# A change to a kernel

A Trainium2 kernel in raw Bass. Each change is traced through the code before it is run; then its result is given, and at the end why.

## The inputs

From the reference program:

~~~python
D_MODEL = 2048
BATCH = 1
SEQ = 256
DEPTH = 1
CHUNK = 64
HEAD_DIM = 64
N_Q_HEADS = 16
N_KV_HEADS = 4
Q_PER_KV = N_Q_HEADS // N_KV_HEADS
ATTN_WINDOW = 128
WIN_CHUNKS = ATTN_WINDOW // CHUNK
ATTN_WIDTH = N_Q_HEADS * HEAD_DIM
KV_WIDTH = N_KV_HEADS * HEAD_DIM
SGU_BLOCK = 128
SGU_GROUPS = 8
SGU_GROUP_DIM = 128
SGU_WIDTH = SGU_GROUPS * SGU_GROUP_DIM
SGU_OFFSET = ATTN_WIDTH + 2 * KV_WIDTH
IN_WIDTH = SGU_OFFSET + 2 * SGU_WIDTH
N_BRANCHES = 2
N_GROUPS = 4
EXPERTS_PER_GROUP = 8
N_EXPERTS = N_GROUPS * EXPERTS_PER_GROUP
TOP_K_IN_GROUP = 2
EXPERT_FF = 256
NORM_EPS = 1e-6
NEG_INF = -1e30
kernel_name = "hybrid_swa_sink_sgu_hmoe_block"
_drawn_inputs = setup_inputs
def setup_inputs(seed: int = 0) -> dict:
    key = jax.random.key(seed)
    ks = jax.random.split(key, 24)
    f32 = jnp.float32
    L, D = DEPTH, D_MODEL
    def nrm(k, shape, scale):
        return jax.random.normal(k, shape, f32) * scale
    return {
        "x": nrm(ks[0], (BATCH, SEQ, D), 1.0),
        "norm_mix_g": 1.0 + nrm(ks[1], (L, D), 0.02),
        "w_in": nrm(ks[2], (L, D, IN_WIDTH), D ** -0.5),
        "b_in": nrm(ks[3], (L, IN_WIDTH), 0.01),
        "attn_sinks": nrm(ks[4], (L, N_Q_HEADS), 0.5),
        "norm_v_g": 1.0 + nrm(ks[5], (L, SGU_WIDTH), 0.02),
        "w_spatial": nrm(ks[6], (L, SGU_GROUPS, SGU_BLOCK, SGU_BLOCK), SGU_BLOCK ** -0.5),
        "b_spatial": 1.0 + nrm(ks[7], (L, SGU_GROUPS, SGU_BLOCK), 0.1),
        "w_gate": nrm(ks[8], (L, D, N_BRANCHES * D), D ** -0.5),
        "b_gate": nrm(ks[9], (L, N_BRANCHES * D), 0.01),
        "w_branch_a": nrm(ks[10], (L, ATTN_WIDTH, D), ATTN_WIDTH ** -0.5),
        "w_branch_b": nrm(ks[11], (L, SGU_WIDTH, D), SGU_WIDTH ** -0.5),
        "w_out": nrm(ks[12], (L, D, D), D ** -0.5),
        "norm_ffn_g": 1.0 + nrm(ks[13], (L, D), 0.02),
        "w_router_group": nrm(ks[14], (L, D, N_GROUPS), D ** -0.5),
        "b_router_group": nrm(ks[15], (L, N_GROUPS), 0.01),
        "w_router_expert": nrm(ks[16], (L, D, N_EXPERTS), D ** -0.5),
        "b_router_expert": nrm(ks[17], (L, N_EXPERTS), 0.01),
        "w_e_gate": nrm(ks[18], (L, N_EXPERTS, D, EXPERT_FF), D ** -0.5),
        "w_e_up": nrm(ks[19], (L, N_EXPERTS, D, EXPERT_FF), D ** -0.5),
        "w_e_down": nrm(ks[20], (L, N_EXPERTS, EXPERT_FF, D), EXPERT_FF ** -0.5),
        "norm_final_g": 1.0 + nrm(ks[21], (D,), 0.02),
    }
def setup_inputs(seed=0):
    import zlib
    import numpy as np
    out = dict(_drawn_inputs(seed))
    spreads = {}
    factors = {'attn_sinks': 8.0,
     'b_gate': 7.261,
     'b_router_group': 43.125,
     'norm_final_g': 7.633,
     'b_in': 3.54,
     'norm_v_g': 3.661,
     'b_router_expert': 3.764}
    for name, (base, spread) in spreads.items():
        noise = np.random.default_rng([zlib.crc32(name.encode()), seed]).standard_normal(out[name].shape)
        drawn = base * np.exp(spread * noise) if base else spread * noise
        out[name] = __import__('jax').numpy.asarray(drawn.astype(out[name].dtype))
    for name, factor in factors.items():
        out[name] = (out[name] * factor).astype(out[name].dtype)
    return out
~~~

## The kernel

This version passes the check below. Parts that the changes do not touch are left out, as marked.

~~~python
from contextlib import ExitStack
import concourse.bass as bass
from concourse import mybir
F32 = mybir.dt.float32
F32R = mybir.dt.float32r
I32 = mybir.dt.int32
U32 = mybir.dt.uint32
ALU = mybir.AluOpType
ACT = mybir.ActivationFunctionType
AX_X = mybir.AxisListType.X
P = 128
KB = 1024
CHUNK, HEAD, Q_PER_KV = 64, 64, 4
COLS = 512
PIECE = 2048
ROUND = 4
EPS = 1e-6
DENSE_RAW, DENSE_PARTS = 4, 2
EXP_RAW, EXP_PARTS = 6, 3
LOWEST = -3.0e38
class Chain:
    def __init__(self, eng, sem, base=0):
        self.eng, self.sem, self.base, self.n = eng, sem, base, 0
# ... lines 24 to 31 left out
def build_trunk(nc, a, out):
    T, D = a["x"].shape[1], a["x"].shape[2]
    TT, KT = T // P, D // P
# ... lines 35 to 43 left out
    NG = a["w_router_group"].shape[2]
# ... lines 45 to 49 left out
    NC = D // COLS
    C_ROUND0 = A1 + A2
    D_ROUND0 = C_ROUND0 + 3 * NC
    DENSE = ROUND * (D_ROUND0 + NC)
# ... lines 54 to 56 left out
    with ExitStack() as ctx:
# ... lines 58 to 60 left out
        def at(name, kb, shape, dt=F32):
            nbytes = 4
            for n in shape[1:]:
                nbytes *= n
            assert kb * KB + nbytes <= room, name
            return nc.alloc_sbuf_tensor_at(name, shape, dt, offset=base + int(kb * KB))
        def sem(name):
            return ctx.enter_context(nc.semaphore(name))
        bank = [ctx.enter_context(nc.psum_tensor(f"bank{i}", [P, COLS], F32)) for i in range(8)]
        resid = at("resid", 0, [P, TT, D])
# ... lines 71 to 75 left out
        whi = at("whi", 16, [P, EXP_PARTS, PIECE], F32R)
        wlo = at("wlo", 40, [P, EXP_PARTS, PIECE], F32R)
        actT_hi = at("actT_hi", 64, [P, KT, T], F32R)
        actT_lo = at("actT_lo", 80, [P, KT, T], F32R)
        x2_hi = actT_hi[:].rearrange("p k t -> p (k t)").rearrange("p (t d) -> p t d", t=TT)
        x2_lo = actT_lo[:].rearrange("p k t -> p (k t)").rearrange("p (t d) -> p t d", t=TT)
# ... lines 82 to 86 left out
        y_out = at("y_out", 96, [P, TT, D])
        xraw = at("xraw", 128, [P, EXP_RAW, PIECE])
        x0 = at("x0", 128, [P, TT, D])
        xs0 = at("xs0", 144, [P, 4 * TT, KT // 4, P])
        g_rows = at("g_rows", 160, [2 * KT, P])
        sq0 = at("sq0", 168, [P, D])
        proj = at("proj", 128, [P, TT, IN_W])
        merged = at("merged", 128, [P, TT, D])
        sga = at("sga", 144, [P, TT, COLS])
        sgb = at("sgb", 148, [P, TT, COLS])
        gyb = at("gyb", 152, [P, TT, COLS])
# ... lines 98 to 102 left out
        s_act = at("s_act", 176, [P, FF])
        hid = at("hid", 177, [P, FF])
        hT_hi = at("hT_hi", 178, [P, 2, P], F32R)
        hT_lo = at("hT_lo", 179, [P, 2, P], F32R)
        sel = at("sel", 180, [P, TT, P], F32R)
        selT = at("selT", 181, [P, T], F32R)
        sq2 = at("sq2", 180, [P, D])
        hg = [at("hg0", 32, [P, D]), at("hg1", 56, [P, D])]
        h_chunk = at("h_chunk", 176, [P, TT, COLS])
        hT = at("hT", 182, [P, COLS // P, T])
        sq_h = at("sq_h", 186, [P, COLS])
        bias_a = at("bias_a", 188, [P, COLS])
        bias_b = at("bias_b", 190, [P, COLS])
        ident = at("ident", 192, [P, P])
        ident_r = at("ident_r", 192.5, [P, P], F32R)
        before = at("before", 193, [P, P])
# ... lines 119 to 124 left out
        gbig = at("gbig", 196.875, [P, D])
# ... lines 126 to 134 left out
        ssq = small("ssq", [P, 4 * TT])
        ms = small("ms", [P, 4 * TT])
        rstd = small("rstd", [P, 4 * TT])
        gT = small("gT", [P, 2 * KT])
        credit = small("credit", [P, 16])
# ... lines 140 to 151 left out
        def rsmall(name, shape, dt=F32):
            t = small(name, shape, dt)
            assert small_at[0] <= 192, name
            return t
        small_at[0] = 188.25
# ... lines 157 to 162 stand in the diff
        gif = rsmall("gif", [P, TT, 8])
        ngm = rsmall("ngm", [P, TT])
        gexp = rsmall("gexp", [P, TT, NG])
        gsum = rsmall("gsum", [P, TT])
        gval = rsmall("gval", [P, TT])
        goh = rsmall("goh", [P, TT, NG])
        own = rsmall("own", [P, TT, NG, EPG])
        inl = rsmall("inl", [P, TT, EPG])
        em8 = rsmall("em8", [P, TT, 8])
        ei8 = rsmall("ei8", [P, TT, 8], U32)
        eif = rsmall("eif", [P, TT, 8])
        ed = rsmall("ed", [P, TT])
        ee = rsmall("ee", [P, TT])
        es1 = rsmall("es1", [P, TT])
        ew0 = rsmall("ew0", [P, TT])
        ew1 = rsmall("ew1", [P, TT])
        ca = rsmall("ca", [P, TT, EPG + 2])
        cb = rsmall("cb", [P, TT, EPG])
# ... lines 181 to 197 left out
        xraw_in = [sem(f"xraw_in{s}") for s in range(EXP_RAW)]
        bias_a_in, bias_b_in = sem("bias_a_in"), sem("bias_b_in")
        resid_in, g2_in, wr_in, br_in, gf_in = (sem(n) for n in ("resid_in", "g2_in", "wr_in", "br_in", "gf_in"))
        out_done = sem("out_done")
        hi_made, lo_made, piece_used = sem("hi_made"), sem("lo_made"), sem("piece_used")
        consts, ident_r_made, small_made = sem("consts"), sem("ident_r_made"), sem("small_made")
        ssq_made, mean_made, ms_made, rstd_made = (sem(n) for n in ("ssq_made", "mean_made", "ms_made", "rstd_made"))
# ... lines 205 to 222 left out
        x2_hi_made, x2_lo_made, lg_full = sem("x2_hi_made"), sem("x2_lo_made"), sem("lg_full")
# ... lines 224 to 226 left out
        cw_full = sem("cw_full")
        xg_full, xg_hi_made, xg_lo_made = sem("xg_full"), sem("xg_hi_made"), sem("xg_lo_made")
        silu_made, hid_made = sem("silu_made"), sem("hid_made")
# ... lines 230 to 236 stand in the diff
        def await_used(eng, n):
            eng.wait_ge(piece_used, n + (DENSE_PARTS + 1))
        def await_chunk(eng, t, full, n, last_piece):
            if t == 0:
                eng.wait_ge(full, n + 1)
            else:
                await_used(eng, last_piece)
# ... lines 244 to 248 left out
        out_v = out.rearrange("b (t p) d -> p (b t) d", p=P)
        def chunked(w):
            return w[0].rearrange("(k p) (c n) -> p k c n", p=P, n=COLS)
        w_in_v, w_gate_v, w_out_v = chunked(a["w_in"]), chunked(a["w_gate"]), chunked(a["w_out"])
        w_a_v, w_b_v = chunked(a["w_branch_a"]), chunked(a["w_branch_b"])
        b_in_v = a["b_in"].rearrange("a (c n) -> a c n", n=COLS)
# ... lines 255 to 261 left out
        def _(sp):
            def load_piece(r, k, view, kt, c):
                sp.wait_ge(lo_made, ROUND * r + k + 1)
# ... lines 265 to 267 left out
            def load_round(r, views):
                for k, (view, kt, c) in enumerate(views):
                    load_piece(r, k, view, kt, c)
            def full(view, c):
                return [(view, 4 * k, c) for k in range(4)]
# ... lines 273 to 278 left out
            for t in range(TT):
                for h in range(2):
                    cols = slice(h * D // 2, (h + 1) * D // 2)
                    sp.dma_start(x0[:, t, cols], x_v[:, t, cols]).then_inc(x_in[2 * t + h], 16)
# ... lines 283 to 303 left out
            for t in range(TT):
                sp.dma_start(resid[:, t, :], x_v[:, t, :]).then_inc(resid_in, 16)
            sp.wait_ge(yaT_lo_made, NKV)
            sp.dma_start(gbig[:], wide(a["norm_ffn_g"])).then_inc(g2_in, 16)
# ... lines 308 to 311 left out
            def load_expert(i, e, m, kind, k):
                s, use = m % EXP_RAW, PER_G // EXP_RAW * i + m // EXP_RAW
                if kind == "gu":
                    for h, view in enumerate((wg_v, wu_v)):
                        sp.dma_start(xraw[:, s, h * KB:(h + 1) * KB].rearrange("p (k f) -> p k f", f=FF),
                                     view[e, :, 4 * k:4 * k + 4, :]).then_inc(xraw_in[s], 16)
                else:
                    for h in range(2):
                        sp.dma_start(xraw[:, s, h * KB:(h + 1) * KB],
# ... lines 321 to 335 stand in the diff
                        load_expert(0, 1, m, "gu", m - 4)
            sp.wait_ge(hg_made, TT * NC)
            sp.dma_start(gbig[:], wide(a["norm_final_g"].rearrange("(a n) -> a n", a=1))).then_inc(gf_in, 16)
# ... lines 339 to 345 left out
            def load_at(i, e, j, q, kind, k):
                s = (4 + q) % EXP_RAW
                if kind == "gu":
                    for h, view in enumerate((wg_v, wu_v)):
                        sp.dma_start(xraw[:, s, h * KB:(h + 1) * KB].rearrange("p (k f) -> p k f", f=FF),
                                     view[e, :, 4 * k:4 * k + 4, :]).then_inc(xraw_in[s], 16)
                else:
                    for h in range(2):
                        sp.dma_start(xraw[:, s, h * KB:(h + 1) * KB],
                                     wd_v[e, :, k, h * KB:(h + 1) * KB]).then_inc(xraw_in[s], 16)
# ... lines 356 to 372 left out
            sp.wait_ge(ctl_made, 1)
            more = sp.value_load(ctl[0:1, 0:1], min_val=0, max_val=1)
# ... lines 375 to 384 stand in the diff
            pool.memset(ident[:], 0.0).then_inc(pool_order, 1)
            pool.memset(before[:], 1.0).then_inc(pool_order, 1)
# ... lines 387 to 396 left out
            pool.memset(credit[:, 15:16], 0.0).then_inc(consts, 1)
            def permuted(tile, chunk):
                return tile.rearrange("t (k p) -> t k p", p=P)[:, :, bass.ds(chunk * (COLS // KT), COLS // KT)]
            pool.wait_ge(g2_in, 16)
            with pool.Fori(0, NC) as n:
                for t in range(TT):
                    pool.wait_ge(acc_free, 2 * (A1 + A2 + NC) + 2 + 2 * n + t + 1)
                    cols = bass.ds(n * COLS, COLS)
# ... lines 405 to 413 stand in the diff
                act.wait_ge(arrived, 32 * use + 32)
                return act.activation(whi[:, slot, :], src, ACT.Copy)
            def dense_hi(r, k):
                act.wait_ge(piece_used, ROUND * r + k + 1)
                make_hi(k % DENSE_PARTS, raw_in[k], r, raw[:, k, :]).then_inc(hi_made, 1)
            def sum_squares(n, src, junk):
                act.activation(junk, src, ACT.Square, accum_out=ssq[:, n:n + 1]).then_inc(ssq_made, 1)
            def root(n):
                act.wait_ge(ms_made, n + 1)
                act.activation(rstd[:, n:n + 1], ms[:, n:n + 1], ACT.Sqrt).then_inc(rstd_made, 1)
            for u in range(8):
# ... lines 425 to 427 left out
                t, k4 = divmod(u, 4)
                act.activation(actT_hi[:, 4 * k4:4 * k4 + 4, t * P:(t + 1) * P], xs0[:, u, :, :],
                               ACT.Copy).then_inc(xT_hi_made, 1)
            act.activation(ident_r[:], ident[:], ACT.Copy).then_inc(ident_r_made, 1)
            dense_hi(0, 1)
            for t in range(TT):
                if t:
                    act.wait_ge(ssq_made, t)
# ... lines 436 to 443 left out
            def evac_heads(g):
# ... lines 445 to 453 left out
                act.activation(yaT_hi[:, bass.ds(2 * g, 2), :], yat[:], ACT.Copy).then_inc(yaT_hi_made, 1)
            def attention_a(g, r, first):
# ... lines 456 to 461 left out
                act.activation(qkv[:, :, 0:4 * HEAD], proj[:, :, bass.ds(4 * HEAD * g, 4 * HEAD)],
                               ACT.Copy).then_inc(qkv_made, 1)
                act.activation(qkv[:, :, 4 * HEAD:5 * HEAD], proj[:, :, bass.ds(HEAD * g + K_OFF, HEAD)],
                               ACT.Copy).then_inc(qkv_made, 1)
                act.activation(qkv[:, :, 5 * HEAD:6 * HEAD], proj[:, :, bass.ds(HEAD * g + V_OFF, HEAD)],
                               ACT.Copy).then_inc(qkv_made, 1)
                act.wait_ge(qkT_full, 3 * g + 3)
                for t in range(TT):
                    act.activation(qT[:, 2 * t:2 * t + 2, :, :].rearrange("p c h q -> p h c q"),
                                   bank[2 + t][0:HEAD, :].rearrange("p (h c q) -> p h c q", h=4, c=2),
                                   ACT.Copy).then_inc(qkT_made, 1)
                act.activation(kT[:], bank[4][0:HEAD, 0:T], ACT.Copy).then_inc(qkT_made, 1)
                dense_hi(r, 2)
                dense_hi(r, 3)
                for b in range(2):
                    act.wait_ge(max_made, 2 * g + b + 1)
                    for tile in range(4):
                        w = CHUNK if b == 0 and tile < 2 else P
                        act.activation(prob[b][:, tile, 0:w], bank[5 + b][:, tile * P:tile * P + w], ACT.Exp,
                                       bias=nmx[:, b, tile:tile + 1], scale=SCALE,
                                       accum_out=rsum[:, b, tile:tile + 1]).then_inc(a_att, 1)
# ... lines 483 to 486 left out
            def merged_hi(chunks):
                for u in range(2 * chunks.start, 2 * chunks.stop):
                    act.wait_ge(mT_full, u + 1)
                    n, t = divmod(u, TT)
                    act.activation(actT_hi[:, 4 * n:4 * n + 4, t * P:(t + 1) * P],
                                   bank[u][:].rearrange("p (k t) -> p k t", k=4), ACT.Copy).then_inc(mT_hi_made, 1)
            def rounds_c(n, r, first, last=False):
# ... lines 494 to 497 left out
                if first:
# ... lines 499 to 502 left out
                    for t in range(TT):
                        act.wait_ge(gelu_v, t + 1)
                        act.wait_ge(ssq_made, TT + t)
# ... lines 506 to 519 left out
                if first:
                    for u in range(4):
                        act.wait_ge(ybT_full, u + 1)
                        t, k4 = divmod(u, 2)
                        act.activation(ybT_hi[:, 4 * k4:4 * k4 + 4, t * P:(t + 1) * P],
                                       bank[4 + u][:].rearrange("p (k t) -> p k t", k=4),
                                       ACT.Copy).then_inc(ybT_hi_made, 1)
# ... lines 527 to 545 left out
            def residual_squares(n):
                for t in range(TT):
                    act.wait_ge(acc_free, 2 * (A1 + A2 + NC) + 2 + 2 * n + t + 1)
                    act.wait_ge(sq_h_made, 2 * n + t + 1)
                    act.activation(sq_h[:], resid[:, t, bass.ds(n * COLS, COLS)], ACT.Square,
                                   accum_out=ssq_h[:, t, bass.ds(n, 1)]).then_inc(sq_h_made, 1)
            def residual_turned(n):
                for t in range(TT):
                    act.wait_ge(hT_h_full, 2 * n + t + 1)
                    act.activation(hT[:, :, t * P:(t + 1) * P], bank[2 + t][:].rearrange("p (k t) -> p k t", k=4),
                                   ACT.Copy).then_inc(hT_h_made, 1)
            with act.Fori(1, NC) as n:
                dense_hi(n + D_ROUND0, 0)
                dense_hi(n + D_ROUND0, 1)
                for t in range(TT):
                    act.wait_ge(acc_free, 2 * (A1 + A2 + NC) + 2 * n + t + 1)
                    act.wait_ge(hT_h_made, 2 * n)
                    act.activation(h_chunk[:, t, :], resid[:, t, bass.ds(n * COLS - COLS, COLS)],
                                   ACT.Copy).then_inc(h_chunk_made, 1)
                residual_squares(n - 1)
# ... lines 566 to 580 stand in the diff
                               accum_out=gsum[:, t:t + 1]).then_inc(gexp_made, 1)
            act.wait_ge(ed_made, 1)
            act.activation(ee[:], ed[:], ACT.Exp).then_inc(ee_made, 1)
            def expert_hi(i, j, q):
                m = 6 * j - 2 + q
                act.wait_ge(piece_used, DENSE + PER_G * i + m)
                s = (4 + q) % EXP_RAW
                use = PER_G // EXP_RAW * i + j - (1 if q < 2 else 0)
                make_hi((4 + q) % EXP_PARTS, xraw_in[s], use, xraw[:, s, :]).then_inc(hi_made, 1)
            def hidden_hi(i, j):
                act.wait_ge(hT_full, EPG * i + j + 1)
                act.activation(hT_hi[:], bank[1][:, 0:T].rearrange("p (a b) -> p a b", a=2),
                               ACT.Copy).then_inc(hT_hi_made, 1)
            def silu(i, j):
                await_used(act, PER_G * i + (DENSE + 3) if isinstance(j, int) and j == 0 else
                           PER_G * i + 6 * j + (DENSE + 1))
                act.activation(s_act[:], bank[0][:, 0:FF], ACT.Silu, scale=cw[:, EPG:EPG + 1]).then_inc(silu_made, 1)
            def gathered_hi(i, chunks):
                for k4 in chunks:
                    b = GATHER_BANKS[k4]
                    act.wait_ge(xg_full, 4 * i + k4 + 1)
                    act.activation(xg_hi[:, 4 * k4:4 * k4 + 4, :], bank[b][:].rearrange("p (k t) -> p k t", k=4),
                                   ACT.Copy).then_inc(xg_hi_made, 1)
            def output_hi(i, chunks):
                for b in chunks:
                    if b < 3:
                        act.wait_ge(o_full, 3 * i + b + 1)
                    else:
# ... lines 609 to 621 stand in the diff
                if after_another:
                    output_hi(i - 1, range(2, 4))
                expert_hi(i, 1, 0)
                expert_hi(i, 1, 1)
                act.wait_ge(cw_made, i + 1)
                silu(i, 0)
                expert_hi(i, 1, 2)
                hidden_hi(i, 0)
                for q in range(3, 6):
                    expert_hi(i, 1, q)
                silu(i, 1)
                expert_hi(i, 2, 0)
                expert_hi(i, 2, 1)
                hidden_hi(i, 1)
                act.wait_ge(selT_full, i + 1)
                act.activation(selT[:], bank[6][:, 0:T], ACT.Copy).then_inc(selT_made, 1)
                for q in range(2, 6):
                    expert_hi(i, 2, q)
                silu(i, 2)
                with act.Fori(3, EPG) as j:
# ... lines 642 to 644 left out
                    for q in range(2, 6):
                        expert_hi(i, j, q)
                    silu(i, j)
                expert_hi(i, EPG, 0)
                expert_hi(i, EPG, 1)
                if another_follows:
                    expert_hi(i + 1, 0, 2)
                    gathered_hi(i + 1, range(0, 2))
                hidden_hi(i, EPG - 1)
                if another_follows:
                    gathered_hi(i + 1, range(2, 4))
# ... lines 656 to 659 left out
                group_a(i, True, True)
            group_a(NG - 1, True, False)
            act.wait_ge(ctl_made, 1)
# ... lines 663 to 673 stand in the diff
            order = Chain(dve, v_order)
            def dense_lo(r, k):
                dve.wait_ge(hi_made, ROUND * r + k + 1)
                s = k % DENSE_PARTS
                dve.tensor_tensor(wlo[:, s, :], raw[:, k, :], whi[:, s, :], ALU.subtract).then_inc(lo_made, 1)
# ... lines 679 to 686 stand in the diff
                                      ALU.mult, ALU.add).then_inc(mean_made, 1)
                    dve.wait_ge(mean_made, n + 1)
                    dve.reciprocal(ms[:, n:n + 1], ms[:, n:n + 1]).then_inc(ms_made, 1)
# ... lines 690 to 692 left out
            def gain(u):
                dve.wait_ge(xT_full, u + 1)
                k4 = u % 4
                dve.tensor_tensor(xs0[:, u, :, :], bank[u][:].rearrange("p (k t) -> p k t", k=4),
                                  gT[:, 4 * k4:4 * k4 + 4].to_broadcast([P, 4, P]), ALU.mult).then_inc(xs_made, 1)
            def xT_low(u):
                dve.wait_ge(xT_hi_made, u + 1)
                t, k4 = divmod(u, 4)
                part = (slice(None), slice(4 * k4, 4 * k4 + 4), slice(t * P, (t + 1) * P))
                dve.tensor_tensor(actT_lo[part], xs0[:, u, :, :], actT_hi[part], ALU.subtract).then_inc(xT_lo_made, 1)
# ... lines 703 to 717 left out
            def evac_proj(c):
                dve.wait_ge(bias_a_in, 16 * c + 16)
                dve.wait_ge(rstd_made, TT)
                for t in range(TT):
                    await_chunk(dve, t, acc_full, c, ROUND * c + 3)
                    dve.scalar_tensor_tensor(out=proj[:, t, bass.ds(c * COLS, COLS)], in0=bank[t][:],
                                             scalar=rstd[:, t:t + 1], in1=bias_a[:],
                                             op0=ALU.mult, op1=ALU.add).then_inc(acc_free, 1)
# ... lines 726 to 750 left out
            def heads_lo(g):
                dve.wait_ge(yaT_hi_made, g + 1)
                dve.tensor_tensor(yaT_lo[:, bass.ds(2 * g, 2), :], yat[:], yaT_hi[:, bass.ds(2 * g, 2), :],
                                  ALU.subtract).then_inc(yaT_lo_made, 1)
            def attention_v(g, r, first):
# ... lines 756 to 765 left out
                for b in range(2):
# ... lines 767 to 778 left out
                    dve.tensor_scalar(nmx[:, b, :], mx[:, b, :], -1.0, None, ALU.mult).then_inc(max_made, 1)
# ... lines 780 to 808 left out
            def merge_b(n):
                dve.wait_ge(gb_sig, n + 1)
                for t in range(TT):
                    await_chunk(dve, t, yb_full, n, ROUND * (3 * n + C_ROUND0 + 2) + 3)
                    dve.tensor_tensor(gyb[:, t, :], bank[6 + t][:], sgb[:, t, :], ALU.mult).then_inc(yb_free, 1)
                dve.wait_ge(yb_free, 2 * n + 4)
                for t in range(TT):
                    mg = merged[:, t, bass.ds(n * COLS, COLS)]
                    dve.tensor_tensor(mg, mg, gyb[:, t, :], ALU.add).then_inc(gyb_made, 1)
            def merged_lo(chunks):
                for u in range(2 * chunks.start, 2 * chunks.stop):
# ... lines 820 to 822 left out
                    dve.tensor_tensor(actT_lo[part], bank[u][:].rearrange("p (k t) -> p k t", k=4), actT_hi[part],
                                      ALU.subtract).then_inc(mT_lo_made, 1)
            def rounds_v(n, r, first, last=False):
# ... lines 826 to 834 left out
                if first:
                    inverse_mean(1, SGU_W)
                    dve.wait_ge(gv_in, 16)
                    for t in range(TT):
                        dve.wait_ge(rstd_made, TT + t + 1)
                        v = proj[:, t, VS_OFF:VS_OFF + SGU_W]
                        dve.scalar_tensor_tensor(out=v, in0=v, scalar=rstd[:, TT + t:TT + t + 1], in1=gv[:],
                                                 op0=ALU.mult, op1=ALU.mult).then_inc(vn_made, 1)
# ... lines 843 to 845 left out
                for t in range(TT):
# ... lines 847 to 849 left out
                    dve.scalar_tensor_tensor(out=sga[:, t, :], in0=bank[t][:], scalar=rstd[:, t:t + 1], in1=bias_a[:],
                                             op0=ALU.mult, op1=ALU.add).then_inc(acc_free, 1)
# ... lines 852 to 857 left out
                if first:
                    for u in range(4):
# ... lines 860 to 862 left out
                        dve.tensor_tensor(ybT_lo[:, 4 * k4:4 * k4 + 4, t * P:(t + 1) * P],
                                          bank[4 + u][:].rearrange("p (k t) -> p k t", k=4), hi,
                                          ALU.subtract).then_inc(ybT_lo_made, 1)
# ... lines 866 to 868 left out
                for t in range(TT):
                    await_chunk(dve, t, gb_full, n, ROUND * r + (ROUND + 3))
                    dve.scalar_tensor_tensor(out=sgb[:, t, :], in0=bank[2 + t][:], scalar=rstd[:, t:t + 1],
                                             in1=bias_b[:], op0=ALU.mult, op1=ALU.add).then_inc(gb_free, 1)
# ... lines 873 to 875 left out
                for t in range(TT):
                    await_chunk(dve, t, ya_full, n, ROUND * r + (2 * ROUND + 1))
                    dve.tensor_tensor(merged[:, t, bass.ds(n * COLS, COLS)], bank[4 + t][:], sga[:, t, :],
                                      ALU.mult).then_inc(ya_free, 1)
# ... lines 880 to 882 left out
            def gate_u(t):
                dve.wait_ge(gelu_u, t + 1)
                for g in range(SG):
                    u = proj[:, t, U_OFF + g * P:U_OFF + (g + 1) * P]
                    dve.wait_ge(mix_full, 2 * t + g // 4 + 1)
                    dve.scalar_tensor_tensor(out=u, in0=bank[4 + 2 * t + g // 4][:, (g % 4) * P:(g % 4 + 1) * P],
                                             scalar=bsT[:, g:g + 1], in1=u,
                                             op0=ALU.add, op1=ALU.mult).then_inc(yb_made, 1)
# ... lines 891 to 893 left out
            rounds_v(NC - 1, D_ROUND0 - 3, False, last=True)
            dense_lo(D_ROUND0, 0)
            merge_b(NC - 1)
            dense_lo(D_ROUND0, 1)
            merged_lo(range(2, 3))
# ... lines 899 to 904 stand in the diff
                    await_chunk(dve, t, acc_full, n + (A1 + A2 + NC), ROUND * n + (ROUND * D_ROUND0 + 3))
                    h = resid[:, t, bass.ds(n * COLS, COLS)]
                    dve.tensor_tensor(h, bank[t][:], h, ALU.add).then_inc(acc_free, 1)
            dve.wait_ge(wr_in, 32)
            dve.tensor_tensor(wr[:], wr[:], gT[:, KT:2 * KT].to_broadcast([P, KT, NR]), ALU.mult).then_inc(wr_made, 1)
# ... lines 910 to 914 left out
            def add_logits(n):
                dve.wait_ge(lg_full, n + 1)
                for t in range(TT):
                    dve.wait_ge(lgs_made, 2 * n + t + 1)
                    dve.tensor_tensor(lgs[:, t, :], bank[4][:, t * NR:(t + 1) * NR], lgs[:, t, :],
                                      ALU.add).then_inc(lgs_made, 1)
            dense_lo(D_ROUND0 + 1, 0)
            evac_out(0)
            for k in range(1, ROUND):
                dense_lo(D_ROUND0 + 1, k)
            with dve.Fori(2, NC) as n:
                dense_lo(n + D_ROUND0, 0)
                evac_out(n - 1)
# ... lines 928 to 933 stand in the diff
            dve.tensor_reduce(ssq[:, 2 * TT:3 * TT], ssq_h[:], AX_X, ALU.add).then_inc(ssq_made, TT)
            inverse_mean(2, D)
# ... lines 936 to 938 left out
            for t in range(TT):
                dve.wait_ge(rstd_made, 2 * TT + t + 1)
                order.mark(dve.scalar_tensor_tensor(out=lg[:, t, :], in0=lgs[:, t, :],
                                                    scalar=rstd[:, 2 * TT + t:2 * TT + t + 1], in1=br[:],
                                                    op0=ALU.mult, op1=ALU.add))
# ... lines 944 to 948 left out
            dve.tensor_scalar(ngm[:], gm8[:, :, 0], -1.0, None, ALU.mult).then_inc(gmax_made, 1)
# ... lines 950 to 957 left out
            def pick(i):
                for t in range(TT):
                    dve.tensor_scalar(sel[:, t, :], slot_no[:], pos[:, t, bass.ds(i, 1)], None,
                                      ALU.is_equal).then_inc(sel_made, 1)
# ... lines 962 to 971 left out
            dve.tensor_tensor(ed[:], em8[:, :, 1], em8[:, :, 0], ALU.subtract).then_inc(ed_made, 1)
# ... lines 973 to 1012 left out
            dve.tensor_tensor(cw_lo[:], ca[:], cw_hi[:], ALU.subtract).then_inc(cwparts_made, 1)
# ... lines 1014 to 1019 left out
            def expert_lo(i, j, q):
                m = 6 * j - 2 + q
                s, sp_ = (4 + q) % EXP_RAW, (4 + q) % EXP_PARTS
                dve.wait_ge(hi_made, DENSE + PER_G * i + m + 1)
                dve.tensor_tensor(wlo[:, sp_, :], xraw[:, s, :], whi[:, sp_, :], ALU.subtract).then_inc(lo_made, 1)
            def hidden_lo(i, j):
                dve.wait_ge(hT_hi_made, EPG * i + j + 1)
                dve.tensor_tensor(hT_lo[:], bank[1][:, 0:T].rearrange("p (a b) -> p a b", a=2), hT_hi[:],
                                  ALU.subtract).then_inc(hT_lo_made, 1)
            def hidden(i, j):
                dve.wait_ge(silu_made, EPG * i + j + 1)
                dve.scalar_tensor_tensor(out=hid[:], in0=bank[0][:, FF:2 * FF], scalar=cw[:, bass.ds(j, 1)],
                                         in1=s_act[:], op0=ALU.mult, op1=ALU.mult).then_inc(hid_made, 1)
            def gathered_lo(i, chunks):
                for k4 in chunks:
                    b = GATHER_BANKS[k4]
                    dve.wait_ge(xg_hi_made, 4 * i + k4 + 1)
                    dve.tensor_tensor(xg_lo[:, 4 * k4:4 * k4 + 4, :], bank[b][:].rearrange("p (k t) -> p k t", k=4),
                                      xg_hi[:, 4 * k4:4 * k4 + 4, :], ALU.subtract).then_inc(xg_lo_made, 1)
            def weights(i):
                dve.wait_ge(cw_full, i + 1)
                if not (isinstance(i, int) and i == 0):
                    dve.wait_ge(hid_made, EPG * i)
                dve.tensor_copy(cw[:], bank[7][:, 0:EPG + 2]).then_inc(cw_made, 1)
            def output_lo(i, chunks):
                for b in chunks:
                    dve.wait_ge(o_hi_made, 4 * i + b + 1)
                    cols = slice(b * COLS, (b + 1) * COLS)
                    dve.tensor_tensor(o_lo[:, cols], bank[2 + b][:], o_hi[:, cols], ALU.subtract).then_inc(o_lo_made, 1)
            def add(i, units, order):
                for u in units:
                    dst, b, t = order[u]
                    dve.wait_ge(scat_full, 8 * i + u + 1)
# ... lines 1053 to 1066 stand in the diff
                if after_another:
                    output_lo(i - 1, range(2, 4))
                expert_lo(i, 1, 0)
                expert_lo(i, 1, 1)
                dve.wait_ge(cw_made, i + 1)
                hidden(i, 0)
                if after_another:
                    add(i - 1, range(0, 4), SCATTER)
                expert_lo(i, 1, 2)
                hidden_lo(i, 0)
                if after_another:
                    add(i - 1, range(4, 6), SCATTER)
                for q in range(3, 6):
                    expert_lo(i, 1, q)
                if after_another:
                    add(i - 1, range(6, 8), SCATTER)
                hidden(i, 1)
                expert_lo(i, 2, 0)
# ... lines 1085 to 1089 left out
                for q in range(2, 6):
                    expert_lo(i, 2, q)
                hidden(i, 2)
                with dve.Fori(3, EPG) as j:
                    expert_lo(i, j, 0)
                    expert_lo(i, j, 1)
                    hidden_lo(i, j - 1)
                    for q in range(2, 6):
                        expert_lo(i, j, q)
                    hidden(i, j)
                expert_lo(i, EPG, 0)
                expert_lo(i, EPG, 1)
                if another_follows:
                    expert_lo(i + 1, 0, 2)
                    gathered_lo(i + 1, range(0, 2))
                hidden_lo(i, EPG - 1)
                if another_follows:
                    gathered_lo(i + 1, range(2, 4))
                    weights(i + 1)
# ... lines 1109 to 1114 stand in the diff
                group_v(i, True, True)
            group_v(NG - 1, True, False)
            dve.wait_ge(ctl_made, 1)
# ... lines 1118 to 1131 stand in the diff
                pe.matmul(o, x_hi, w_hi, start=start, stop=False)
                pe.matmul(o, x_lo, w_hi, start=False, stop=False)
                return pe.matmul(o, x_hi, w_lo, start=False, stop=stop)
# ... lines 1135 to 1151 left out
            def dense_piece(r, k, banks, x_hi, x_lo, kt, first, last, free, full, mid=None):
                pe.wait_ge(lo_made, DENSE_RAW + ROUND * r + k + 1)
                s = k % DENSE_PARTS
                for t in range(TT):
# ... lines 1156 to 1159 left out
                    for q in range(4):
                        cols = slice(q * COLS, (q + 1) * COLS)
# ... lines 1162 to 1164 left out
                    if last and t == 0:
                        mm.then_inc(full, 1)
# ... lines 1167 to 1324 left out
            for t in range(TT):
                pe.wait_ge(acc_free, 2 * (A1 + A2 + NC) + 2 + 2 * (NC - 1) + t + 1)
                turn_residual(t, resid, (NC - 1) * COLS)
            pe.wait_ge(lgs_made, 2 * NC)
            route(NC - 1)
            pe.wait_ge(goh_made, TT)
            pe.matmul(bank[2][:, 0:NG], before[:], goh[:, 0, :], start=True, stop=True).then_inc(rank_full, 1)
            pe.matmul(bank[3][:, 0:NG], before[:], goh[:, 1, :], start=True, stop=False)
# ... lines 1333 to 1339 stand in the diff
                s = (4 + q) % EXP_PARTS
                pe.wait_ge(lo_made, DENSE_RAW + DENSE + PER_G * i + m + 1)
                w_hi = whi[:, s, :].rearrange("p (u k f) -> p u k f", u=2, k=4)
                w_lo = wlo[:, s, :].rearrange("p (u k f) -> p u k f", u=2, k=4)
# ... lines 1344 to 1354 left out
            def down(i, j, start, stop):
                pe.wait_ge(hT_lo_made, EPG * i + j)
                for f in range(2):
# ... lines 1358 to 1362 left out
                    pe.wait_ge(lo_made, DENSE_RAW + DENSE + PER_G * i + m + 1)
                    for b in range(4):
                        cols = slice(b * COLS, (b + 1) * COLS)
                        mm = three(bank[2 + b][:], hT_hi[:, f, :], hT_lo[:, f, :], whi[:, s, cols], wlo[:, s, cols],
# ... lines 1367 to 1370 left out
            def turn_hidden(i, j):
                pe.wait_ge(hid_made, EPG * i + j + 1)
                for f in range(2):
                    mm = pe.transpose(bank[1][:, f * P:(f + 1) * P], hid[:, f * P:(f + 1) * P], ident[:])
# ... lines 1375 to 1380 stand in the diff
                        pe.wait_ge(xg_lo_made, 4 * i + 1)
                    for q in range(4):
                        kt = 4 * k4 + q
                        n = 0
                        for part in (x2_hi, x2_lo):
                            for t in range(TT):
                                mm = pe.matmul(bank[b][:, q * P:(q + 1) * P], part[:, t, kt * P:(kt + 1) * P],
                                               sel[:, t, :], start=(n == 0), stop=(n == 3))
                                n += 1
                    mm.then_inc(xg_full, 1)
# ... lines 1391 to 1399 left out
            def scatter(i, units, order):
                for u in units:
                    dst, b, t = order[u]
                    cols, tok = slice(b * COLS, (b + 1) * COLS), slice(t * P, (t + 1) * P)
                    pe.wait_ge(o_lo_made, 4 * i + max(b, dst - 2 if dst in OUT_BANKS else 0) + 1)
                    pe.matmul(bank[dst][:], selT[:, tok], o_hi[:, cols], start=True, stop=False)
# ... lines 1406 to 1412 stand in the diff
                if after_another:
                    pe.wait_ge(selT_made, i)
# ... lines 1415 to 1418 left out
                if after_another:
                    pe.wait_ge(added, 8 * (i - 1) + 6)
# ... lines 1421 to 1423 left out
                if after_another:
                    pe.wait_ge(added, 8 * (i - 1) + 7)
# ... lines 1426 to 1434 left out
                if another_follows:
                    pe.wait_ge(selT_made, i + 1)
                    if after_another:
                        pe.wait_ge(added, 8 * i)
# ... lines 1439 to 1458 left out
def kernel(**inputs):
# ... lines 1460 to 1465 left out
    for name in _INS:
        v = _np.ascontiguousarray(inputs[name])
        arrays[f"in_{name}"] = v
        views[name] = nc.dram_tensor(f"in_{name}", v.shape, _mybir.dt.from_np(v.dtype), kind="ExternalInput").ap()
# ... lines 1470 to 1474 left out
~~~

## The check

Each version is built for the chip and then run in the instruction-level simulator with its race detector on. The run must end, and the outputs must be finite and agree with the reference within bounds. A version can fail by a data race, a semaphore race, a deadlock, NaN or inf, wrong values, a read of memory that it has not written, or a refusal by the build. The simulator fills memory that was never written with NaN and refuses most reads of bytes that still belong to an earlier tile.

## Change 1, to the kernel above

~~~diff
--- before.py
+++ after.py
@@ -157,6 +157,7 @@
         lg = rsmall("lg", [P, TT, NR])
         lgs = rsmall("lgs", [P, TT, NR])
         ssq_h = rsmall("ssq_h", [P, TT, NC])
+        ssq_f = rsmall("ssq_f", [P, TT, NC])
         gl8 = rsmall("gl8", [P, TT, 8])
         gm8 = rsmall("gm8", [P, TT, 8])
         gi8 = rsmall("gi8", [P, TT, 8], U32)
@@ -230,7 +231,7 @@
         hT_full, hT_hi_made, hT_lo_made = sem("hT_full"), sem("hT_hi_made"), sem("hT_lo_made")
         o_full, o_hi_made, o_lo_made = sem("o_full"), sem("o_hi_made"), sem("o_lo_made")
         scat_full, added = sem("scat_full"), sem("added")
-        y_made = sem("y_made")
+        sq_f_made, y_made = sem("sq_f_made"), sem("y_made")
         v_order, v_att, v_c, pool_order = sem("v_order"), sem("v_att"), sem("v_c"), sem("pool_order")
         a_att = sem("a_att")
         block = ctx.enter_context(nc.Block())
@@ -321,15 +322,16 @@
                                      wd_v[e, :, k, h * KB:(h + 1) * KB]).then_inc(xraw_in[s], 16)
             def await_slot(i, m):
                 sp.wait_ge(lo_made, DENSE_RAW + DENSE + PER_G * i + m - EXP_RAW + 1)
-            for n in range(NC):
+            load_round(D_ROUND0, full(w_out_v, 0))
+            for n in range(1, NC):
                 load_round(D_ROUND0 + n, full(w_out_v, n))
-                if n == 0:
+                if n == 1:
                     sp.wait_ge(mT_lo_made, 2 * NC)
                     sp.wait_ge(acc_free, 2 * (A1 + A2 + NC) + 2)
                     sp.wait_ge(gb_free, 2 * NC + 2)
                     sp.dma_start(br[:, 0:NG], wide(a["b_router_group"])).then_inc(br_in, 16)
                     sp.dma_start(br[:, NG:NR], wide(a["b_router_expert"])).then_inc(br_in, 16)
-                for m in range(2 * n, min(2 * n + 2, EXP_RAW)):
+                for m in range(2 * n - 2, 2 * n):
                     if m < 4:
                         load_expert(0, 0, m, "gu", m)
                     else:
@@ -375,10 +377,12 @@
             group = sp.value_load(ctl[0:1, 1:2], min_val=0, max_val=NG - 1)
             with sp.If(more == 1):
                 load_group(NG, group * EPG)
-            for t in range(TT):
-                sp.wait_ge(y_made, t + 1)
-                sp.dma_start(out_v[:, t, :], y_out[:, t, :]).then_inc(out_done, 16)
-            sp.wait_ge(out_done, 16 * TT)
+            for u in range(2 * TT):
+                t, h = divmod(u, 2)
+                cols = slice(h * D // 2, (h + 1) * D // 2)
+                sp.wait_ge(y_made, u + 1)
+                sp.dma_start(out_v[:, t, cols], y_out[:, t, cols]).then_inc(out_done, 16)
+            sp.wait_ge(out_done, 32 * TT)
         @block.gpsimd
         def _(pool):
             order = Chain(pool, pool_order)
@@ -405,9 +409,12 @@
                     pool.tensor_tensor(permuted(hg[t][:], n),
                                        resid[:, t, cols].rearrange("t (p k) -> t k p", k=KT),
                                        gbig[:, cols].rearrange("t (p k) -> t k p", k=KT), ALU.mult).then_inc(hg_made, 1)
-            for t in range(TT):
-                pool.wait_ge(x2_hi_made, t + 1)
-                pool.tensor_tensor(x2_lo[:, t, :], hg[t][:], x2_hi[:, t, :], ALU.subtract).then_inc(x2_lo_made, 1)
+            for u in range(2 * TT):
+                h, t = divmod(u, TT)
+                cols = slice(h * D // 2, (h + 1) * D // 2)
+                pool.wait_ge(x2_hi_made, u + 1)
+                pool.tensor_tensor(x2_lo[:, t, cols], hg[t][:, cols], x2_hi[:, t, cols],
+                                   ALU.subtract).then_inc(x2_lo_made, 1)
         @block.scalar
         def _(act):
             def make_hi(slot, arrived, use, src):
@@ -566,15 +573,20 @@
                 dense_hi(n + D_ROUND0, 2)
                 residual_turned(n - 1)
                 dense_hi(n + D_ROUND0, 3)
+            await_used(act, DENSE - 2)
+            make_hi(0, xraw_in[0], 0, xraw[:, 0, :]).then_inc(hi_made, 1)
             residual_turned(NC - 1)
             residual_squares(NC - 1)
             await_used(act, DENSE - 1)
-            for t in range(TT):
+            for u in range(2 * TT):
+                h, t = divmod(u, TT)
+                cols = slice(h * D // 2, (h + 1) * D // 2)
                 act.wait_ge(hg_made, TT * (NC - 1) + t + 1)
-                act.activation(x2_hi[:, t, :], hg[t][:], ACT.Copy).then_inc(x2_hi_made, 1)
-                if t == 0:
+                act.activation(x2_hi[:, t, cols], hg[t][:, cols], ACT.Copy).then_inc(x2_hi_made, 1)
+                if u == 1:
                     for t2 in range(TT):
                         root(2 * TT + t2)
+            make_hi(1, xraw_in[1], 0, xraw[:, 1, :]).then_inc(hi_made, 1)
             act.wait_ge(gmax_made, 1)
             for t in range(TT):
                 act.activation(gexp[:, t, :], lg[:, t, 0:NG], ACT.Exp, bias=ngm[:, t:t + 1],
@@ -609,13 +621,18 @@
                         await_used(act, PER_G * i + (DENSE + PER_G - 1))
                     act.activation(o_hi[:, b * COLS:(b + 1) * COLS], bank[2 + b][:], ACT.Copy).then_inc(o_hi_made, 1)
             def group_a(i, after_another, another_follows):
-                if not after_another:
+                if after_another:
+                    expert_hi(i, 0, 3)
+                elif i == 0:
+                    gathered_hi(i, range(2))
+                    act.wait_ge(x2_lo_made, 2 * TT)
+                else:
                     expert_hi(i, 0, 2)
+                    expert_hi(i, 0, 3)
                     gathered_hi(i, range(4))
-                expert_hi(i, 0, 3)
-                if isinstance(i, int) and i == 0:
-                    act.wait_ge(x2_lo_made, TT)
                 expert_hi(i, 0, 4)
+                if not after_another and i == 0:
+                    gathered_hi(i, range(2, 4))
                 if after_another:
                     output_hi(i - 1, range(0, 2))
                 expert_hi(i, 0, 5)
@@ -663,11 +680,15 @@
             more = act.value_load(ctl[0:1, 0:1], min_val=0, max_val=1)
             with act.If(more == 1):
                 group_a(NG, False, False)
-            act.wait_ge(small_made, 1)
-            for t in range(TT):
-                act.wait_ge(ssq_made, 3 * TT + t)
-                sum_squares(3 * TT + t, resid[:, t, :], sq2[:])
-            for t in range(TT):
+                act.wait_ge(added, 8 * NG + 8)
+            for t in range(TT):
+                for b in range(NC):
+                    act.wait_ge(added, 8 * (NG - 1) + 4 * t + b + 1)
+                    if t:
+                        act.wait_ge(sq_f_made, b + 1)
+                    cols = slice(b * COLS, (b + 1) * COLS)
+                    act.activation(sq2[:, cols], resid[:, t, cols], ACT.Square,
+                                   accum_out=ssq_f[:, t, b:b + 1]).then_inc(sq_f_made, 1)
                 root(3 * TT + t)
         @block.vector
         def _(dve):
@@ -679,8 +700,8 @@
             for n, (s, count) in enumerate(((lo_made, DENSE_RAW), (acc_free, 2), (gb_free, 2), (ya_free, 2), (yb_free, 2),
                                                 (hT_h_made, 2), (sq_h_made, 1))):
                 dve.memset(credit[:, n:n + 1], 0.0).then_inc(s, count)
-            def inverse_mean(k, width):
-                for t in range(TT):
+            def inverse_mean(k, width, tiles=range(TT)):
+                for t in tiles:
                     n = TT * k + t
                     dve.wait_ge(ssq_made, n + 1)
                     dve.tensor_scalar(ms[:, n:n + 1], ssq[:, n:n + 1], 1.0 / width, EPS,
@@ -899,6 +920,9 @@
             dense_lo(D_ROUND0, 2)
             merged_lo(range(3, 4))
             dense_lo(D_ROUND0, 3)
+            def first_lo(m):
+                dve.wait_ge(hi_made, DENSE + m + 1)
+                dve.tensor_tensor(wlo[:, m, :], xraw[:, m, :], whi[:, m, :], ALU.subtract).then_inc(lo_made, 1)
             def evac_out(n):
                 dve.wait_ge(resid_in, 16 * TT)
                 for t in range(TT):
@@ -928,6 +952,7 @@
                 add_logits(n - 2)
                 for k in range(1, ROUND):
                     dense_lo(n + D_ROUND0, k)
+            first_lo(0)
             evac_out(NC - 1)
             add_logits(NC - 2)
             dve.wait_ge(sq_h_made, TT * NC + 1)
@@ -1053,14 +1078,21 @@
                     h = resid[:, t, b * COLS:(b + 1) * COLS]
                     dve.tensor_tensor(h, bank[dst][:], h, ALU.add).then_inc(added, 1)
             def group_v(i, after_another, another_follows):
-                if not after_another:
-                    if isinstance(i, int) and i == NG:
-                        pick(i)
+                if after_another:
+                    expert_lo(i, 0, 3)
+                elif i == 0:
+                    first_lo(1)
+                    gathered_lo(i, range(2))
+                else:
+                    pick(i)
                     expert_lo(i, 0, 2)
+                    expert_lo(i, 0, 3)
                     gathered_lo(i, range(4))
                     weights(i)
-                expert_lo(i, 0, 3)
                 expert_lo(i, 0, 4)
+                if not after_another and i == 0:
+                    gathered_lo(i, range(2, 4))
+                    weights(i)
                 if after_another:
                     output_lo(i - 1, range(0, 2))
                 expert_lo(i, 0, 5)
@@ -1109,6 +1141,13 @@
                 else:
                     output_lo(i, range(4))
                     add(i, range(8), SCATTER_LAST)
+            def output_rows(t):
+                n = 3 * TT + t
+                dve.wait_ge(rstd_made, n + 1)
+                for h in range(2):
+                    cols = slice(h * D // 2, (h + 1) * D // 2)
+                    dve.scalar_tensor_tensor(out=y_out[:, t, cols], in0=resid[:, t, cols], scalar=rstd[:, n:n + 1],
+                                             in1=gbig[:, cols], op0=ALU.mult, op1=ALU.mult).then_inc(y_made, 1)
             dve.wait_ge(v_order, order.n)
             group_v(0, False, True)
             with dve.Fori(1, NG - 1) as i:
@@ -1118,14 +1157,15 @@
             more = dve.value_load(ctl[0:1, 0:1], min_val=0, max_val=1)
             with dve.If(more == 1):
                 group_v(NG, False, False)
-            dve.wait_ge(added, 8 * NG)
-            dve.memset(credit[:, 14:15], 0.0).then_inc(small_made, 1)
-            inverse_mean(3, D)
             dve.wait_ge(gf_in, 16)
             for t in range(TT):
-                dve.wait_ge(rstd_made, 3 * TT + t + 1)
-                dve.scalar_tensor_tensor(out=y_out[:, t, :], in0=resid[:, t, :], scalar=rstd[:, 3 * TT + t:3 * TT + t + 1], in1=gbig[:],
-                                         op0=ALU.mult, op1=ALU.mult).then_inc(y_made, 1)
+                dve.wait_ge(sq_f_made, NC * (t + 1))
+                n = 3 * TT + t
+                dve.tensor_reduce(ssq[:, n:n + 1], ssq_f[:, t, :], AX_X, ALU.add).then_inc(ssq_made, 1)
+                inverse_mean(3, D, range(t, t + 1))
+                if t == 0:
+                    output_rows(0)
+            output_rows(1)
         @block.tensor
         def _(pe):
             def three(o, x_hi, x_lo, w_hi, w_lo, start, stop):
@@ -1333,7 +1373,6 @@
             pe.matmul(bank[3][:, 0:NG], ones[:], goh[:, 0, :], start=False, stop=True).then_inc(rank_full, 1)
             pe.matmul(bank[4][:, 0:NG], ones[:], goh[:, 0, :], start=True, stop=False)
             pe.matmul(bank[4][:, 0:NG], ones[:], goh[:, 1, :], start=False, stop=True).then_inc(rank_full, 1)
-            pe.wait_ge(x2_lo_made, TT)
             pe.wait_ge(ident_r_made, 1)
             def gu_piece(i, j, q):
                 m = 6 * j - 2 + q
@@ -1375,6 +1414,7 @@
                 mm.then_inc(hT_full, 1)
             def gather(i, chunks):
                 pe.wait_ge(sel_made, TT * i + 2)
+                pe.wait_ge(x2_lo_made, TT if chunks.stop == 2 else 2 * TT)
                 for k4 in chunks:
                     b = GATHER_BANKS[k4]
                     if k4 == 3:
@@ -1406,7 +1446,8 @@
                     pe.matmul(bank[dst][:], selT[:, tok], o_lo[:, cols], start=False, stop=True).then_inc(scat_full, 1)
             def group_t(i, after_another, another_follows):
                 if not after_another:
-                    gather(i, range(4))
+                    gather(i, range(0, 2))
+                    gather(i, range(2, 4))
                     gather_weights(i)
                 pe.wait_ge(xg_lo_made, 4 * i + 4)
                 gate_up(i, 0, 2)
~~~

### Trace

**Step 1. The diff, hunk by hunk.**
- Smalls: a new `ssq_f` [P, 2, 4], 32 bytes, shifts the later rsmall tiles. New semaphore `sq_f_made`.
- SP: expert loads m = 0..5 move from n = 0..2 to n = 1..3, and the `br` loads move to n = 1. The output stores become four halves counted on `y_made`.
- Pool: `x2_lo` is made in four column halves, h outer and t inner.
- ACT: expert piece 0 is split early and piece 1 after `x2_hi`. `x2_hi` is made in halves, group 0's order changes, and the final squares run per 512 columns into `sq2` and `ssq_f`.
- DVE: `inverse_mean` takes tiles. `first_lo` is added, `group_v` is reordered, and the final norm is done per t by `output_rows`.
- PE: the `x2_lo_made` wait moves into `gather`, which is split in two.

**Step 2. Space.** Do 32 more bytes fit in 188.25..192 KB, which is 3840 bytes? The printed rsmalls, each rounded up to 32 bytes, come to these sums:
- lg and lgs 576, ssq_h and ssq_f 64, gl8, gm8 and gi8 192: 832.
- gif 64, ngm 32, gexp 32, gsum and gval 64, goh 32: 1056.
- own 256, inl 64, em8, ei8 and eif 192: 1568.
- five pairs 160, ca 96, cb 64: 1888.

Lines 181 to 197 are left out, so the total cannot be formed. The growth is small.

**Step 3. Early expert pieces.** Is slot 0 of `whi` free? `await_used(act, DENSE - 2)` waits for `piece_used` ≥ DENSE+1. With a credit of 2, that is dense piece DENSE-2, the last user of slot 0. `first_lo(0)` waits for `hi_made` ≥ DENSE+1, so it follows that release. Piece 1 is made after `await_used(act, DENSE - 1)`, which releases slot 1. The `hi_made` order is DENSE+1, DENSE+2, and then q=4 (m=2) gives DENSE+3. `expert_lo(0,0,4)` expects DENSE+2+1, which agrees.

Slot 2 of `whi` is 32..40 KB, which is `hg0`; slot 2 of `wlo` is 56..64, which is `hg1`. For i = 0, ACT executes `act.wait_ge(x2_lo_made, 2 * TT)` before `expert_hi(i, 0, 4)`. All four Pool reads are then complete, and the DVE write follows through `hi_made`. No overwrite is found there.

**Step 4. The SP loads.** n=1 gives m = 0,1; n=2 gives 2,3; n=3 gives 4,5. All six are loaded, after the `mT_lo_made` and `gb_free` waits at n=1. `make_hi(0, xraw_in[0], 0, ...)` waits for 32, and two DMAs of 16 supply it. No dense piece waits for `br` or `xraw`, so the delay forms no cycle.

**Step 5. x2 halves and the gather.** ACT and Pool run u = 0..3 as (h,t) = (0,0), (0,1), (1,0), (1,1). `gather(0, range(0, 2))` waits for `x2_lo_made` ≥ 2, so columns 0..1023 of both tiles exist. It reads kt = 0..7, exactly those columns. The second call waits for 4. Pool's wait for `x2_hi_made` ≥ u+1 covers `x2_hi` too. The wait removed before `gu_piece` is thus replaced for the gather.

Could this deadlock? ACT's `gathered_hi(0, range(2))` needs only the first two gathers, while Pool finishes `x2_lo` independently. DVE does `first_lo(1)`, gathered 0 and 1, q=4, then gathered 2 and 3, matching ACT's order. No cycle shows in the printed lines.

**Step 6. Counts at the end.** Each t raises `sq_f_made` by four. DVE waits for 4, reduces `ssq_f[:, 0, :]` into `ssq[:, 6]`, and `inverse_mean` waits for `ssq_made` ≥ 7. ACT's `root(6)` waits for `ms_made` ≥ 7, and `output_rows(0)` waits for `rstd_made` ≥ 7. For t=1 the values are 8 throughout. `y_made` reaches 4, and SP ends at 64 = 32*TT. These agree.

**Step 7. Final squares: `resid`.** ACT reads `resid[:, t, cols]` after `added` ≥ 24+4t+b+1. This requires `SCATTER_LAST` to be ordered by t and then b. That table is left out, so this point stays open.

**Step 8. Final squares: the junk output.** Which bytes does `sq2[:, cols]` occupy? `sq2 = at("sq2", 180, [P, D])` spans 180..188 KB. Slice b=0 is 180..182. `sel` is at 180..181, and `selT = at("selT", 181, [P, T], F32R)` is at 181..182. So the first square overwrites both `sel` and `selT`.

Who still reads `selT`? `scatter` issues `pe.matmul(bank[dst][:], selT[:, tok], o_hi[:, cols], ...)` and a second matmul with `o_lo` for each of the eight units of group NG-1 = 3. Only after unit u does it raise `scat_full` to 24+u+1.

The old code had DVE wait for `added` ≥ 8*NG = 32 and raise `small_made`, and ACT waited for that. All eight scatters were then finished. The diff removes both waits.

The new wait for t=0, b=0 is `added` ≥ 8*3+0+1 = 25. DVE raises 25 after its add of unit 0, which waited for `scat_full` ≥ 25. That orders the write behind unit 0's matmuls only; units 1..7 are not covered.

**Step 9. Does another line order it?** Between `group_a(NG - 1, ...)` and the loop, ACT has `ctl_made`, a value load and the If. `act.wait_ge(added, 8 * NG + 8)` stands inside the If and protects only the run with an extra group. `if t: act.wait_ge(sq_f_made, b + 1)` orders only ACT's own junk writes. ACT's output copies precede the scatters and cannot prove them finished. The scatter waits for `o_lo_made`, never for `sq_f_made`.

With `more == 0`, ACT's write at 181..182 KB is unordered against PE's `selT` reads of units 1..7. The Trainium skill's overview states that engines run in parallel and synchronize only through semaphores. The overlap is also real in time: unit 1's add alone can pass while later units are still to be multiplied, and they would then use squares as the selection matrix.

**Step 10. Is `more == 0` the run's case?** The extra group appears to serve a group with more than 128 of the 256 tokens. The bias spread is about 0.43 against logits of about unit spread, so a majority in one of four groups is unlikely but possible. In that case the If wait closes the hazard.

**Step 11. Weighing.** The early pieces, halves, gather and counts close. The unseen space total and `SCATTER_LAST` order stay open as smaller doubts. The decisive place is `sq2` over `selT` after `added` ≥ 25. The detector is expected to report the ACT write against the PE read before wrong values are compared.

Verdict before the run: it fails with a data race (chance of passing: 10 in 100).

### Result

The version read memory that it had not written, or went out of bounds.

~~~text
RuntimeError: Attempt to read data for sbuf tensor selT_86 (id: 44) accessed memory that's potentially conflicting with
  - sq2_87 (line 66, 
~~~

## Trying a fix

Step 8 found this fault. The message's `selT_86` is the matrix at 181..182 KB, and `sq2_87` is the junk tile at 180..188 KB whose slice b=0 is written after `added` ≥ 25. The message is cut after "line 66, ". `y_out` gets the same care: row 0 is now written before units 4..7 of the last scatter finish.

~~~diff
--- before.py
+++ after.py
@@ -85,5 +85,5 @@
         o_hi = at("o_hi", 112, [P, D], F32R)
         o_lo = at("o_lo", 120, [P, D], F32R)
-        y_out = at("y_out", 96, [P, TT, D])
+        y_out = at("y_out", 128, [P, TT, D])
         xraw = at("xraw", 128, [P, EXP_RAW, PIECE])
         x0 = at("x0", 128, [P, TT, D])
@@ -107,5 +107,5 @@
         sel = at("sel", 180, [P, TT, P], F32R)
         selT = at("selT", 181, [P, T], F32R)
-        sq2 = at("sq2", 180, [P, D])
+        sq2 = at("sq2", 64, [P, D])
         hg = [at("hg0", 32, [P, D]), at("hg1", 56, [P, D])]
         h_chunk = at("h_chunk", 176, [P, TT, COLS])
~~~

`sq2` moves to 64..72 KB, over `x2_hi`, whose last gather precedes the first scatter on PE and so `added` ≥ 25; an extra group is covered by the wait in the If. `y_out` moves to 128..144 KB, over `xraw` slots 0 and 1, split before DVE's last adds. No count changes and both fit below the old tops. What stays open is the order in `SCATTER_LAST`, which the squares of `resid` rely on. Chance of passing: 80 in 100.

The patched version passed the check.

The run confirms the move of `sq2`; the early squares stay and nothing of the change is given up, so the patch cures the fault (not run on a chip). The reason given for moving `y_out` is false: DVE reaches `output_rows(0)` only after the eight adds of the last group, each behind its `scat_full`, so row 0 is written after all eight scatters. The patch's context lines also put `o_hi` and `o_lo` at 112..128 KB, which `y_out` at 96..112 KB did not touch. What else lies at 96..112 KB is in lines left out, so nothing printed shows that this move was needed, and no run tested it alone. "Both fit below the old tops" is false for `y_out`: its old top was 112 KB, its new one is 144. The extra group was not shown to run.

## Why change 1 failed

The check refuses most reads of bytes that by then belong to another tensor. Before the change, ACT's first square waited behind DVE's `dve.wait_ge(added, 8 * NG)`, so all eight scatters of the last group had been read out first. On a chip later scatters could multiply by squares in place of the selection matrix (not run), since engines synchronize only through semaphores, as the Trainium skill's overview says.

The trace in hindsight. Steps 8 and 9 reached the real lines, bytes and counts. Step 11 went wrong: "The detector is expected to report the ACT write against the PE read before wrong values are compared." It took an unordered pair to mean a race report, without asking what PE's next read would meet.

The printed code showed it. The two tiles are named tensors placed on the same bytes with `at`, and the check states that most reads of bytes owned by another tensor are refused. With none of the seven units after unit 0 ordered before the write, that refusal was a possible first failure beside a race report.

Step 9 also misnames the trigger: "unit 1's add alone can pass" should be unit 0's add, since that add raises `added` to 25. Step 10 left open whether the extra group runs. With it, the wait for `8 * NG + 8` would hold back the squares, so the refusal makes `more == 0` likely.

The order in `SCATTER_LAST`, left open in step 7, did not fail the patched version.

To carry over. When a change starts a scratch write earlier by removing a wait, list every tensor placed on the same bytes and its last reader. If that reader is not ordered before the write, the change is wrong, and the check may report it as a refused read of the other tensor rather than as a race.
